# A change to a kernel

A Trainium2 kernel in Tile for eight cores. Each change is traced through the code before it is run; then its result is given, and at the end why.

## The inputs

From the reference program:

~~~python
D_MODEL = 2048
BATCH = 1
SEQ = 256
DEPTH = 1
HEAD_DIM = 128
A_HEADS = 12
DILATED_PATTERNS = ((128, 1), (512, 4), (2048, 16))
B_HEADS = 8
M_HEADS = 4
M_HEAD_DIM = 256
MEM_LEN = 256
A_WIDTH = A_HEADS * HEAD_DIM
B_WIDTH = B_HEADS * HEAD_DIM
M_WIDTH = M_HEADS * M_HEAD_DIM
N_BRANCH = 3
BLK = 128
REL_BUCKETS = 32
REL_MAX_DIST = 2048
EPS = 1e-6
IN_WIDTHS = (A_WIDTH, A_WIDTH, A_WIDTH, A_WIDTH,
             B_WIDTH, B_WIDTH, B_WIDTH, B_WIDTH, B_HEADS,
             M_WIDTH, M_WIDTH, N_BRANCH * D_MODEL)
IN_COLS = 4 * A_WIDTH + 4 * B_WIDTH + B_HEADS + 2 * M_WIDTH + N_BRANCH * D_MODEL
kernel_name = "hybrid_gated_dilated_fox_memory_block"
_drawn_inputs = setup_float32
def setup_float32(seed: int = 0) -> dict:
    key = jax.random.key(0)
    ks = jax.random.split(key, 20)
    f32 = jnp.float32
    def gain(k, shape):
        return 1.0 + 0.02 * jax.random.normal(k, shape, f32)
    return {
        "x": jax.random.normal(ks[0], (BATCH, SEQ, D_MODEL), f32),
        "mem": jax.random.normal(ks[1], (BATCH, MEM_LEN, D_MODEL), f32),
        "norm_g": gain(ks[2], (DEPTH, D_MODEL)),
        "mem_norm_g": gain(ks[3], (DEPTH, D_MODEL)),
        "w_in": jax.random.normal(ks[4], (DEPTH, D_MODEL, IN_COLS), f32) * D_MODEL ** -0.5,
        "b_forget": jnp.linspace(2.0, 6.0, B_HEADS, dtype=f32)[None]
                    + 0.1 * jax.random.normal(ks[5], (DEPTH, B_HEADS), f32),
        "b_gate": 0.02 * jax.random.normal(ks[6], (DEPTH, N_BRANCH, D_MODEL), f32),
        "rel_bias": 0.1 * jax.random.normal(ks[7], (REL_BUCKETS, A_HEADS), f32),
        "q_norm_a": gain(ks[8], (DEPTH, HEAD_DIM)),
        "k_norm_a": gain(ks[9], (DEPTH, HEAD_DIM)),
        "q_norm_b": gain(ks[10], (DEPTH, HEAD_DIM)),
        "k_norm_b": gain(ks[11], (DEPTH, HEAD_DIM)),
        "q_norm_m": gain(ks[12], (DEPTH, M_HEAD_DIM)),
        "k_norm_m": gain(ks[13], (DEPTH, M_HEAD_DIM)),
        "w_mem_kv": jax.random.normal(ks[14], (DEPTH, D_MODEL, 2 * M_WIDTH), f32) * D_MODEL ** -0.5,
        "w_proj_a": jax.random.normal(ks[15], (DEPTH, A_WIDTH, D_MODEL), f32) * A_WIDTH ** -0.5,
        "w_proj_b": jax.random.normal(ks[16], (DEPTH, B_WIDTH, D_MODEL), f32) * B_WIDTH ** -0.5,
        "w_proj_m": jax.random.normal(ks[17], (DEPTH, M_WIDTH, D_MODEL), f32) * M_WIDTH ** -0.5,
        "w_out": jax.random.normal(ks[18], (DEPTH, D_MODEL, D_MODEL), f32) * D_MODEL ** -0.5,
    }
def setup_float32(seed=0):
    import zlib
    import numpy as np
    out = dict(_drawn_inputs(seed))
    spreads = {}
    factors = {'norm_g': 8.0,
     'mem_norm_g': 8.0,
     'b_gate': 8.0,
     'rel_bias': 8.0,
     'q_norm_a': 8.0,
     'k_norm_a': 8.0,
     'q_norm_b': 8.0,
     'k_norm_b': 8.0,
     'q_norm_m': 8.0,
     'k_norm_m': 8.0}
    for name, (base, spread) in spreads.items():
        noise = np.random.default_rng([zlib.crc32(name.encode()), seed]).standard_normal(out[name].shape)
        drawn = base * np.exp(spread * noise) if base else spread * noise
        out[name] = __import__('jax').numpy.asarray(drawn.astype(out[name].dtype))
    for name, factor in factors.items():
        out[name] = (out[name] * factor).astype(out[name].dtype)
    return out
def setup_inputs():
    return {k: jnp.asarray(v).astype(jnp.bfloat16) for k, v in setup_float32(0).items()}
~~~

## The kernel

This version passes the check below.

~~~python
import math
import numpy as np
import ml_dtypes
from concourse import bass, mybir
from concourse.masks import make_identity
from concourse.replica_groups import get_cc_xor_peer_info
BF = mybir.dt.bfloat16
HF = mybir.dt.float16
F32 = mybir.dt.float32
ALU = mybir.AluOpType
ACTF = mybir.ActivationFunctionType
AX = mybir.AxisListType
GROUPS = [list(range(8))]
NEG = -1.0e30
MASK = -60000.0
EPS = 1e-6
KT = 16
def input_shard_spec():
    return {}
def _bias_basis():
    d = 255 - np.arange(512)
    dc = np.maximum(d, 1).astype(np.float32)
    large = 16 + (np.log(dc / np.float32(16)) / np.float32(math.log(128)) * 16).astype(np.int32)
    bucket = np.where(d < 16, np.maximum(d, 0), np.minimum(large, 31))
    m = ((d >= 0) & (d <= 128)).astype(int) + ((d >= 0) & (d % 4 == 0)) + ((d >= 0) & (d % 16 == 0))
    out = np.zeros((34, 512), np.float32)
    for y in range(512):
        if m[y] > 0:
            out[bucket[y], y] = 1.0
    ln = np.where(m > 0, np.log(np.maximum(m, 1)), NEG).astype(np.float32)
    hi = ln.astype(ml_dtypes.bfloat16).astype(np.float32)
    out[32] = hi
    out[33] = np.where(m > 0, ln - hi, 0.0)
    return out.astype(ml_dtypes.bfloat16)
def kernel(tc, ins, outs):
    nc = tc.nc
    out = outs[0][0]
    pid = nc.partition_id()
    r = pid % 2
    p = pid // 2
    x, mem = ins["x"][0], ins["mem"][0]
    w_in, w_kv = ins["w_in"][0], ins["w_mem_kv"][0]
    def inline(name, arr):
        return nc.inline_tensor(arr.view(np.uint8), name=name).bitcast(BF)
    j = np.arange(128)[:, None]
    k = np.arange(128)[None, :]
    flip_d = inline("c_flip", np.eye(128, dtype=np.float32)[::-1].astype(ml_dtypes.bfloat16))
    tri = np.stack([j <= k, np.where(k <= j, 0.0, NEG)], axis=1).astype(np.float32)
    tri_d = inline("c_tri", tri.reshape(128, 256).astype(ml_dtypes.bfloat16))
    oh_d = inline("c_oh", _bias_basis())
    scr_f = nc.dram_tensor("scr_f", [3, 384], HF)
    scr_r = nc.dram_tensor("scr_r", [256], F32)
    from contextlib import ExitStack
    PE, ACT, DVE, POOL, SP = (
        mybir.EngineType.PE,
        mybir.EngineType.Activation,
        mybir.EngineType.DVE,
        mybir.EngineType.Pool,
        mybir.EngineType.SP,
    )
    with ExitStack() as es:
        pool = es.enter_context(tc.sbuf_pool(name="sbuf", bufs=1))
        acc = es.enter_context(tc.psum_pool(name="acc", bufs=4))
        tpp = es.enter_context(tc.psum_pool(name="tpp", bufs=2))
        att = es.enter_context(tc.psum_pool(name="att", bufs=2))
        es.enter_context(tc.manual_schedule(engines={PE, ACT, DVE, POOL, SP}))
        gp = nc.gpsimd
        def new_acc():
            return acc.tile([128, 512], F32, name="acc", tag="acc")
        def new_acc_h():
            return acc.tile([128, 1024], HF, name="acch", tag="acc")
        def new_att_h():
            return att.tile([128, 1024], BF, name="atth", tag="att")
        def new_tp(dt):
            return tpp.tile([128, 512 if dt == F32 else 1024], dt, name="tp", tag="tp")
        def new_att():
            return att.tile([128, 512], F32, name="att", tag="att")
        wv = w_in.rearrange("(kt p) c -> p kt c", p=128)
        kvv = w_kv.rearrange("(kt p) c -> p kt c", p=128)
        xv = x.rearrange("(t p) c -> p t c", p=128)
        xs = pool.tile([128, 2, 2048], BF, name="xs")
        ms = pool.tile([32, 2048], BF, name="ms")
        msn = pool.tile([32, 2048], HF, name="msn")
        tri = pool.tile([128, 5, 128], BF, name="tri")
        flip = pool.tile([128, 128], BF, name="flip")
        xres = pool.tile([128, 2, 256], BF, name="xres")
        RING = 14
        PACE = 4
        FREE = 12
        SLOT = 2304
        flight = []
        st = dict(next=0, issued=0, used=0)
        def paced(inst):
            if len(flight) >= FREE + PACE:
                tc.add_manual_dep(
                    inst.ins,
                    flight[-PACE].ins.name,
                    mybir.DependencyInfo(mybir.DependencyClass.Sync, mybir.DependencyReason.DATA),
                    reason="pace the weight stream",
                )
            if st.get("after"):
                tc.add_manual_dep(
                    inst.ins,
                    st["after"].ins.name,
                    mybir.DependencyInfo(mybir.DependencyClass.Sync, mybir.DependencyReason.DATA),
                    reason="the broadcast goes first",
                )
            flight.append(inst)
        chunks = []
        loaded = {}
        def ring(nk, n, parts, late=0):
            chunks.append((nk, n, parts, late))
        def plain(f):
            chunks.append(f)
        def load_x(c, eng=nc.sync):
            paced(eng.dma_start(out=xs[:, :, c * 512 : (c + 1) * 512], in_=xv[:, :, c * 512 : (c + 1) * 512]))
        plain(lambda: load_x(0))
        offBF, offBS = r * 3072 + p * 256 + 6144, r * 1024 + p * 256 + 7168
        for c in range(4):
            if 0 < c < 3:
                plain(lambda c=c: load_x(c + 1))
            k0 = c * 4
            ring(
                4,
                512,
                [
                    (0, 256, lambda k0=k0: wv[:, k0 : k0 + 4, bass.ds(offBF, 256)]),
                    (256, 256, lambda k0=k0: wv[:, k0 : k0 + 4, bass.ds(offBS, 256)]),
                ],
            )
        plain(lambda: paced(nc.sync.dma_start(out=ms[:], in_=mem[bass.ds(pid * 32, 32), :])))
        offM = r * 1024 + p * 256 + 10240
        for h in range(2):
            ring(8, 264, [(0, 264, lambda h=h: wv[:, h * 8 : h * 8 + 8, bass.ds(offM, 264)])])
        plain(
            lambda: paced(
                nc.sync.dma_start(out=tri[:, 0:4:3, :], in_=tri_d[:, :].rearrange("p (a c) -> p a c", a=2))
            )
        )
        AK = ((0, 6), (6, 11), (11, 16))
        for off in (r * 4608 + p * 384, r * 1536 + p * 384 + 1536):
            for k0, k1 in AK:
                ring(k1 - k0, 384, [(0, 384, lambda k0=k0, k1=k1, off=off: wv[:, k0:k1, bass.ds(off, 384)])])
        for h in range(2):
            ring(8, 256, [(0, 256, lambda h=h: kvv[:, h * 8 : h * 8 + 8, bass.ds(r * 1024 + p * 256, 256)])])
        plain(lambda: paced(nc.sync.dma_start(out=flip[:], in_=flip_d[:, :])))
        for u in range(2):
            plain(
                lambda u=u: paced(
                    nc.sync.dma_start(
                        out=xres[:, :, u * 128 : u * 128 + 128], in_=xv[:, :, bass.ds(pid * 128 + u * 1024, 128)]
                    )
                )
            )
        GORD = (1, 0, 2)
        for b in GORD:
            for h in range(2):
                ring(
                    8,
                    256,
                    [(0, 256, lambda h=h, b=b: wv[:, h * 8 : h * 8 + 8, bass.ds(pid * 256 + (12296 + b * 2048), 256)])],
                )
        def wcols(name, k0, k1):
            return lambda: ins[name][0].rearrange("(kt p) c -> p kt c", p=128)[:, k0:k1, bass.ds(pid * 256, 256)]
        ring(8, 256, [(0, 256, wcols("w_proj_b", 0, 8))])
        ring(6, 256, [(0, 256, wcols("w_proj_a", 0, 6))])
        ring(6, 256, [(0, 256, wcols("w_proj_a", 6, 12))])
        ring(8, 256, [(0, 256, wcols("w_proj_m", 0, 8))])
        wo = ins["w_out"][0].rearrange("(kt p) c -> p kt c", p=128)
        for h in range(2):
            ring(
                8,
                256,
                [
                    (u * 128, 128, lambda h=h, u=u: wo[:, h * 8 : h * 8 + 8, bass.ds(pid * 128 + u * 1024, 128)])
                    for u in range(2)
                ],
                h,
            )
        held = []
        def want():
            st["used"] += 1
            prefetch()
            return loaded[st["used"] - 1]
        def prefetch():
            while st["next"] < len(chunks) and (st["issued"] < max(st["used"], 1) - 1 + RING or callable(chunks[st["next"]])):
                ch = chunks[st["next"]]
                st["next"] += 1
                if callable(ch):
                    ch()
                    continue
                nk, n, parts, late = ch
                tile = pool.tile([128, SLOT], BF, name="W", tag="W", bufs=RING)
                v = tile[:, 0 : nk * n].rearrange("p (k n) -> p k n", k=nk)
                cuts = (0, nk) if len(parts) > 1 else (0, nk // 2, nk)
                for i, (o, w, f) in enumerate(parts):
                    def load(o=o, w=w, f=f, v=v, cuts=cuts):
                        for k0, k1 in zip(cuts, cuts[1:]):
                            paced(nc.sync.dma_start(out=v[:, k0:k1, o : o + w], in_=f()[:, k0:k1, :]))
                    if i < len(parts) - late:
                        load()
                    else:
                        held.append(load)
                loaded[st["issued"]] = v
                st["issued"] += 1
        ident = pool.tile([128, 128], BF, name="ident")
        make_identity(nc, ident[:])
        sm = pool.tile([46, 128], BF, name="sm")
        nc.scalar.dma_start(out=sm[0:16, :], in_=ins["norm_g"][0].rearrange("(a b) -> a b", b=128))
        load_x(1, nc.scalar)
        nc.scalar.preload_act_table_set("natural_log_exp_and_others")
        tab = pool.tile([34, 12], BF, name="tab")
        gp.memset(tab[:], 1.0)
        gp.dma_start(out=tab[0:32, :], in_=ins["rel_bias"][:, :])
        oh = pool.tile([34, 384], BF, name="oh")
        gp.dma_start(out=oh[:], in_=oh_d[:, bass.ds(128 - r * 128, 384)])
        bfb = pool.tile([128, 8], BF, name="bfb")
        gp.dma_start(out=bfb[:], in_=ins["b_forget"][0].partition_broadcast(128))
        gp.dma_start(out=sm[32:33, :], in_=ins["q_norm_a"][:, :])
        gp.dma_start(out=sm[33:34, :], in_=ins["k_norm_a"][:, :])
        gp.dma_start(out=sm[34:35, :], in_=ins["q_norm_b"][:, :])
        gp.dma_start(out=sm[35:36, :], in_=ins["k_norm_b"][:, :])
        gp.dma_start(out=sm[36:38, :], in_=ins["q_norm_m"][0].rearrange("(a b) -> a b", b=128))
        gp.dma_start(out=sm[38:40, :], in_=ins["k_norm_m"][0].rearrange("(a b) -> a b", b=128))
        gp.dma_start(out=sm[16:32, :], in_=ins["mem_norm_g"][0].rearrange("(a b) -> a b", b=128))
        for b in range(3):
            gp.dma_start(
                out=sm[40 + 2 * b : 42 + 2 * b, :],
                in_=ins["b_gate"][0, b, bass.ds(pid * 256, 256)].rearrange("(j c) -> j c", c=128),
            )
        eF = pool.tile([128, 2, 2, 8, 128], BF, name="eF")
        gp.memset(eF[:, :, :, 1:, :], 0.0)
        for blk, val in ((1, 1.0), (2, 0.0), (4, NEG)):
            gp.memset(tri[:, blk, :], val)
        SC = 32.0
        eps_x = pool.tile([128, 1], F32, name="eps_x")
        nc.vector.memset(eps_x[:], EPS / SC / SC)
        eps_h = pool.tile([128, 1], F32, name="eps_h")
        nc.vector.memset(eps_h[:], EPS)
        warm = pool.tile([128, 512], BF, name="warm")
        nc.vector.memset(warm[:], 0.0)
        def rsqrt(name, ss, n, mul, eps):
            y = pool.tile([128, n], F32, name=f"rq_{name}")
            nc.scalar.activation(y[:], ss, ACTF.Ln, scale=mul, bias=eps[:])
            nc.scalar.activation(y[:], y[:], ACTF.Exp, scale=-0.5)
            return y
        wps = new_att()
        for _ in range(4):
            nc.tensor.matmul(wps[:], warm[:, 0:128], warm[:], start=True, stop=True)
        cols = pool.tile([128, 46], F32, name="cols")
        identh = pool.tile([128, 128], HF, name="identh")
        nc.vector.tensor_copy(identh[:], ident[:])
        junk = pool.tile([128, 2048], BF, name="junk")
        xT = pool.tile([128, KT, 256], HF, name="xT")
        mT = pool.tile([128, 256, KT], HF, name="mT")
        mT1 = pool.tile([128, 32, KT], HF, name="mT1")
        def transposed(k0, n):
            ps = new_tp(BF)
            if k0 == 0:
                small = new_att_h()
                nc.tensor.transpose(small[:, 0:16], sm[0:16, :], ident[0:16, 0:16])
                nc.vector.tensor_scalar(cols[:, 0:16], small[:, 0:16], 1.0 / SC, None, ALU.mult)
            v = ps[:].rearrange("p (k t) -> p k t", k=4)
            for kk in range(n):
                for t in range(2):
                    nc.tensor.transpose(
                        v[:, kk, t * 128 : t * 128 + 128],
                        xs[:, t, (k0 + kk) * 128 : (k0 + kk) * 128 + 128],
                        ident[:],
                    )
            w = 1 if k0 == 0 else 2
            for kk in range(0, n, w):
                k = k0 + kk
                g = cols[:, k : k + w].unsqueeze(2).to_broadcast([128, w, 256])
                nc.vector.tensor_tensor(xT[:, k : k + w, :], v[:, kk : kk + w], g, ALU.mult)
        G = {
            "a": pool.tile([128, 7, 384], HF, name="G_a"),
            "b": pool.tile([128, 7, 256], HF, name="G_b"),
            "m": pool.tile([128, 7, 256], HF, name="G_m"),
        }
        slotF = [0, 6]
        slotS = [1, 2]
        def evac(eng, dst, src, rs):
            if eng == "v":
                nc.vector.tensor_scalar(dst, src, rs, None, ALU.mult)
            else:
                nc.scalar.activation(dst, src, ACTF.Copy, scale=rs)
        def slot(nm, s):
            return G[nm][:, s, :]
        def exchange(nm):
            g = G[nm]
            with tc.collective(
                replica_groups=GROUPS, shared_outs=[g[:, 3:6, :]], sems=1, alternate_barrier_sems=True
            ) as cc:
                (recv,) = cc.sems
                for arm in tc.SwitchCoreId([mybir.EngineType.Pool], n=128):
                    peer = get_cc_xor_peer_info(arm.logical, 1, node_id_4=arm.node_id_4)
                    rr = arm.logical % 2
                    m = peer.peer_dma_mask
                    kw = dict(remote_sem=recv, pid=peer.peer_pid, routing_id=peer.peer_routing_id, dma_engine_mask=m)
                    cc.remote_dma(g[:, 3, :], g[:, 6 - 6 * rr, :], **kw)
                    cc.remote_dma(g[:, 4:6, :], g[:, 1:3, :], **kw)
                    cc.wait_inc(recv, 2 * m.bit_count(), acquire=[g[:, 3:6, :]])
        def broadcast(dst, src):
            with tc.collective(replica_groups=GROUPS, shared_outs=[dst], sems=1) as cc:
                inc = cc.remote_dma_broadcast_einops(dst, src, remote_sem=cc.sems[0], repeat="R p f -> S p R f")
                cc.wait_inc(cc.sems[0], inc, acquire=[dst])
        frow = pool.tile([3, 384], HF, name="frow")
        T_A = pool.tile([128, 3, 256], HF, name="T_A")
        def bias_a():
            psf = new_att()
            tabm = pool.tile([34, 3], BF, name="tabm")
            nc.vector.tensor_copy(tabm[:], tab[:, bass.ds(p * 3, 3)])
            nc.tensor.matmul(psf[0:3, 0:384], tabm[:], oh[:], start=True, stop=True)
            nc.vector.tensor_scalar(frow[:], psf[0:3, 0:384], MASK, None, ALU.max)
        aB = [new_acc() for _ in range(2)]
        ssx = pool.tile([128, 2, 4], F32, name="ssx")
        def x_chunk(c):
            if c == 0:
                transposed(0, 2)
                transposed(2, 2)
            else:
                transposed(4 * c, 4)
            for t in range(2):
                nc.scalar.activation(
                    junk[:, 0:512], xs[:, t, c * 512 : c * 512 + 512], ACTF.Square, accum_out=ssx[:, t, c : c + 1]
                )
        def b_cols(W, c, n0, n1):
            for kk in range(4):
                for t in range(2):
                    nc.tensor.matmul(
                        aB[t][:, n0:n1],
                        xT[:, c * 4 + kk, t * 128 : t * 128 + 128],
                        W[:, kk, n0:n1],
                        start=c == 0 and kk == 0 and n0 == 0,
                        stop=c == 3 and kk == 3,
                    )
        ssm = pool.tile([32, 1], F32, name="ssm")
        rsm = pool.tile([32, 1], F32, name="rsm")
        def mem_stats():
            nc.scalar.activation(junk[0:32, :], ms[:], ACTF.Square, accum_out=ssm[:])
            nc.scalar.activation(rsm[:], ssm[:], ACTF.Ln, scale=1.0 / 2048, bias=eps_h[0:32, :])
            nc.scalar.activation(rsm[:], rsm[:], ACTF.Exp, scale=-0.5)
        def mem_transpose():
            ps = new_tp(HF)
            for kt in range(KT):
                nc.tensor.transpose(
                    ps[:, kt * 32 : kt * 32 + 32], msn[:, kt * 128 : kt * 128 + 128], identh[0:32, 0:32]
                )
            nc.vector.tensor_tensor(
                mT1[:].rearrange("p t k -> p k t"),
                ps[:, 0:512].rearrange("p (k t) -> p k t", k=KT),
                cols[:, 16:32].unsqueeze(2).to_broadcast([128, KT, 32]),
                ALU.mult,
            )
        prefetch()
        x_chunk(0)
        W = want()
        b_cols(W, 0, 0, 256)
        x_chunk(1)
        b_cols(W, 0, 256, 512)
        x_chunk(2)
        W = want()
        b_cols(W, 1, 0, 256)
        b_cols(W, 1, 256, 512)
        x_chunk(3)
        W = want()
        b_cols(W, 2, 0, 256)
        b_cols(W, 2, 256, 512)
        ssx2 = pool.tile([128, 2], F32, name="ssx2")
        nc.vector.tensor_reduce(ssx2[:], ssx[:], AX.X, ALU.add)
        rs_x = rsqrt("x", ssx2[:], 2, 1.0 / 2048 / SC / SC, eps_x)
        mem_stats()
        bias_a()
        b_cols(want(), 3, 0, 512)
        for t in range(2):
            evac("v", slot("b", slotF[t]), aB[t][:, 0:256], rs_x[:, t : t + 1])
            evac("s", slot("b", slotS[t]), aB[t][:, 256:512], rs_x[:, t : t + 1])
        nc.vector.tensor_scalar(msn[:], ms[:], rsm[:], None, ALU.mult)
        exchange("b")
        gp.dma_start(out=scr_f[:, :], in_=frow[:])
        gp.dma_start(out=scr_r[:].rearrange("(t p) -> p t", p=128), in_=rs_x[:])
        def small_vectors():
            pst = new_tp(BF)
            nc.tensor.transpose(pst[:, 0:46], sm[:, :], ident[0:46, 0:46])
            nc.vector.tensor_scalar(cols[:, 16:32], pst[:, 16:32], 1.0 / SC, None, ALU.mult)
            nc.vector.tensor_copy(cols[:, 32:46], pst[:, 32:46])
            for i, (a, b, s) in enumerate(((32, 33, 128), (34, 35, 128), (36, 38, 256), (37, 39, 256))):
                nc.vector.scalar_tensor_tensor(
                    gqk[:, i : i + 1], cols[:, a : a + 1], 1.0 / math.sqrt(s), cols[:, b : b + 1], ALU.mult, ALU.mult
                )
            nc.vector.tensor_scalar(bgh[:], cols[:, 40:46], 0.5, None, ALU.mult)
        gqk = pool.tile([128, 4], F32, name="gqk")
        bgh = pool.tile([128, 6], F32, name="bgh")
        rbc = pool.tile([128, 256], F32, name="rbc")
        lfe = pool.tile([128, 8, 16], HF, name="lfe")
        T_B = pool.tile([128, 2, 256], F32, name="T_B")
        def bias_b():
            lfm = pool.tile([128, 2, 2], HF, name="lfm")
            lfe0 = lfe[:, 0, :].rearrange("p (t h) -> p t h", t=2)
            nc.vector.tensor_copy(lfm[:], lfe0[:, :, bass.ds(p * 2, 2)])
            mk = tri[:].rearrange("p b c -> p (b c)")[:, bass.ds(384 - r * 128, 256)]
            psc = new_att()
            for i in range(2):
                for t in range(2):
                    nc.tensor.matmul(
                        psc[:, i * 256 + t * 128 : i * 256 + 256],
                        lfm[:, t, i : i + 1].to_broadcast([128, 128]),
                        tri[:, 0 : 2 - t, :],
                        start=t == 0,
                        stop=t == 1,
                    )
            nc.vector.tensor_tensor(
                T_B[:],
                mk.unsqueeze(1).to_broadcast([128, 2, 256]),
                psc[:].rearrange("p (h k) -> p h k", h=2),
                ALU.subtract,
            )
        everyO = {
            "a": pool.tile([128, 8, 3, 128], BF, name="eO_a"),
            "b": pool.tile([128, 8, 2, 128], BF, name="eO_b"),
            "m": pool.tile([128, 8, 2, 128], BF, name="eO_m"),
        }
        sent = {}
        coll = {}
        def send(dst, src, i):
            return coll["cc"].remote_dma_broadcast_einops(
                dst, src, remote_sem=coll["cc"].sems[i], repeat="R p f -> S p R f"
            )
        def attention(nm):
            g = G[nm]
            nch = 3 if nm == "a" else 2
            n = nch * 128
            nh = 1 if nm == "m" else nch
            dh = n // nh
            dk = dh // 128
            sq = pool.tile([128, 3 * n], HF, name="sq", tag="sq")
            gf = g[:, bass.ds(r * 3, 3), :].rearrange("p s n -> p (s n)")
            gz = g[:, bass.ds(r * 3 + 3, 1), :].squeeze(1)
            sqs = 1.0 / 64
            nc.scalar.activation(sq[:], gf, ACTF.Square, scale=sqs)
            V = pool.tile([128, 2, n], HF, name=f"V_{nm}")
            nc.vector.tensor_copy(V[:], g[:, bass.ds(4 - r * 3, 2), :])
            yield
            ss = pool.tile([128, 3 * nh], F32, name=f"ssh_{nm}")
            nc.vector.tensor_reduce(ss[:], sq[:].rearrange("p (g d) -> p g d", d=dh), AX.X, ALU.add)
            rs = rsqrt(nm, ss[:], 3 * nh, 1.0 / dh / sqs / sqs, eps_h)
            yield
            kn = pool.tile([128, 3, n], HF, name=f"kn_{nm}")
            nc.vector.tensor_tensor(
                kn[:].rearrange("p s (h d) -> p (s h) d", d=dh),
                gf.rearrange("p (g d) -> p g d", d=dh),
                rs[:].unsqueeze(2).to_broadcast([128, 3 * nh, dh]),
                ALU.mult,
            )
            yield
            gi = {"a": 0, "b": 1, "m": 2}[nm]
            qT = pool.tile([128, nch, 128], HF, name=f"qT_{nm}")
            kT = pool.tile([128, nch, 256], HF, name=f"kT_{nm}")
            ps = new_acc_h() if nm == "m" else new_tp(HF)
            for c in range(nch):
                nc.tensor.transpose(ps[:, c * 128 : c * 128 + 128], kn[:, 0, c * 128 : c * 128 + 128], identh[:])
            if nm == "m":
                for c in range(2):
                    nc.vector.tensor_scalar(
                        qT[:, c, :], ps[:, c * 128 : c * 128 + 128], gqk[:, gi + c : gi + c + 1], None, ALU.mult
                    )
            else:
                nc.vector.tensor_scalar(
                    qT[:].rearrange("p c q -> p (c q)"), ps[:, 0:n], gqk[:, gi : gi + 1], None, ALU.mult
                )
            ps = new_acc_h() if nm == "m" else new_tp(HF)
            for c in range(nch):
                for t in range(2):
                    nc.tensor.transpose(
                        ps[:, c * 256 + t * 128 : c * 256 + t * 128 + 128],
                        kn[:, 1 + t, c * 128 : c * 128 + 128],
                        identh[:],
                    )
            nc.scalar.copy(kT[:].rearrange("p c q -> p (c q)"), ps[:, 0 : 2 * n])
            yield
            th = pool.tile([128, n], F32, name="th", tag="th", bufs=2)
            nc.vector.tensor_scalar(th[:], gz, -80.0, None, ALU.max)
            nc.scalar.activation(th[:], th[:], ACTF.Exp, scale=-1.0)
            nc.scalar.activation(th[:], th[:], ACTF.Ln, bias=1.0)
            nc.scalar.activation(th[:], th[:], ACTF.Exp, scale=-1.0)
            yield
            P = pool.tile([128, nh * 256], HF, name=f"P_{nm}")
            den = pool.tile([128, nh], F32, name=f"den_{nm}")
            mx = pool.tile([128, nh], F32, name=f"mx_{nm}")
            srcs = []
            for h0 in range(0, nh, 2):
                hs = list(range(h0, min(h0 + 2, nh)))
                m = len(hs)
                S = new_att()
                for i, h in enumerate(hs):
                    if nm == "a":
                        nc.tensor.matmul(
                            S[:, i * 256 : i * 256 + 256], flip[:], T_A[:, h, :], start=True, stop=False
                        )
                    for c in range(dk):
                        nc.tensor.matmul(
                            S[:, i * 256 : i * 256 + 256],
                            qT[:, h * dk + c, :],
                            kT[:, h * dk + c, :],
                            start=c == 0 and nm != "a",
                            stop=c == dk - 1,
                        )
                Sv = S[:, 0 : m * 256].rearrange("p (h k) -> p h k", h=m)
                src = S
                if nm == "b":
                    src = pool.tile([128, 512], F32, name="sb")
                    sv = src[:].rearrange("p (h k) -> p h k", h=2)
                    nc.vector.tensor_tensor(sv, Sv, T_B[:], ALU.add)
                    Sv = sv
                nc.vector.tensor_reduce(mx[:, h0 : h0 + m], Sv, AX.X, ALU.max, negate=True)
                srcs.append((hs, src))
            yield
            for hs, src in srcs:
                for i, h in enumerate(hs):
                    nc.scalar.activation(
                        P[:, h * 256 : h * 256 + 256],
                        src[:, i * 256 : i * 256 + 256],
                        ACTF.Exp,
                        bias=mx[:, h : h + 1],
                        accum_out=den[:, h : h + 1],
                    )
            yield
            ps = new_tp(HF)
            for i in range(2 * nh):
                nc.tensor.transpose(ps[:, i * 128 : i * 128 + 128], P[:, i * 128 : i * 128 + 128], identh[:])
            PT = pool.tile([128, nh * 256], HF, name=f"PT_{nm}")
            if nh < 3:
                nc.vector.tensor_copy(PT[:], ps[:, 0 : nh * 256])
            else:
                nc.vector.tensor_copy(PT[:, 0:256], ps[:, 0:256])
                nc.scalar.copy(PT[:, 256 : nh * 256], ps[:, 256 : nh * 256])
            rd = pool.tile([128, nh], F32, name=f"rd_{nm}")
            nc.vector.reciprocal(rd[:], den[:])
            sz = pool.tile([128, n], F32, name=f"sz_{nm}")
            nc.vector.tensor_tensor(sz[:], th[:], gz, ALU.mult)
            yield
            O = new_att()
            for h in range(nh):
                for t in range(2):
                    nc.tensor.matmul(
                        O[:, h * dh : h * dh + dh],
                        PT[:, h * 256 + t * 128 : h * 256 + t * 128 + 128],
                        V[:, t, h * dh : h * dh + dh],
                        start=t == 0,
                        stop=t == 1,
                    )
            og = pool.tile([128, n], BF, name=f"og_{nm}")
            for h in range(nh):
                sl = slice(h * dh, h * dh + dh)
                nc.vector.scalar_tensor_tensor(og[:, sl], O[:, sl], rd[:, h : h + 1], sz[:, sl], ALU.mult, ALU.mult)
            yield
            ps = new_tp(BF)
            for c in range(nch):
                nc.tensor.transpose(ps[:, c * 128 : c * 128 + 128], og[:, c * 128 : c * 128 + 128], ident[:])
            oT = pool.tile([128, n], BF, name=f"oT_{nm}")
            done = nc.vector.tensor_copy(oT[:], ps[:, 0:n])
            if nm == "m":
                st["after"] = done
                for load in held:
                    load()
            dst = everyO[nm][:].rearrange("p r c q -> p r (c q)")
            if nm == "b":
                broadcast(dst, oT[:])
            else:
                sent[nm] = send(dst, oT[:], "am".index(nm))
            yield
        def proj_a(s):
            aA = [new_acc() for _ in range(2)]
            for k0, k1 in AK:
                W = want()
                for kt in range(k0, k1):
                    for t in range(2):
                        nc.tensor.matmul(
                            aA[t][:, 0:384],
                            xT[:, kt, t * 128 : t * 128 + 128],
                            W[:, kt - k0, :],
                            start=kt == 0,
                            stop=kt == KT - 1,
                        )
                    if kt % 2 and kt != KT - 1:
                        yield
            for t in range(2):
                evac("vs"[t], slot("a", (slotF, slotS)[s][t]), aA[t][:, 0:384], rs_x[:, t : t + 1])
            yield
        def proj_kv():
            aK = [new_acc() for _ in range(2)]
            for h in range(2):
                W = want()
                for kk in range(8):
                    kt = h * 8 + kk
                    for t in range(2):
                        nc.tensor.matmul(
                            aK[t][:, 0:256],
                            mT[:, t * 128 : t * 128 + 128, kt],
                            W[:, kk, :],
                            start=kt == 0,
                            stop=kt == KT - 1,
                        )
                    if kk == 3:
                        yield
                if h == 0:
                    yield
            for t in range(2):
                evac("s", slot("m", slotS[t]), aK[t][:, 0:256], SC)
            exchange("m")
            yield
        gth = pool.tile([128, 3, 2, 256], BF, name="gth")
        gss = {}
        def gates():
            for b in GORD:
                pg = new_acc()
                for h in range(2):
                    W = want()
                    for q in range(2):
                        for kk in range(q * 4, q * 4 + 4):
                            kt = h * 8 + kk
                            for jj in range(2):
                                nc.tensor.matmul(
                                    pg[:, jj * 256 : jj * 256 + 256],
                                    W[:, kk, jj * 128 : jj * 128 + 128],
                                    xT[:, kt, :],
                                    start=kt == 0 and jj == 0,
                                    stop=kt == KT - 1 and jj == 1,
                                )
                        if not (h == 1 and q == 1):
                            yield
                gs = pool.tile([128, 2, 256], F32, name=f"gs{b}")
                gss[b] = gs
                nc.vector.tensor_tensor(
                    gs[:],
                    pg[:].rearrange("p (j t) -> p j t", j=2),
                    rbc[:].unsqueeze(1).to_broadcast([128, 2, 256]),
                    ALU.mult,
                )
                yield
        def gate_tanh(b):
            for jj in range(2):
                nc.scalar.activation(
                    gth[:, b, jj, :], gss[b][:, jj, :], ACTF.Tanh, scale=0.5, bias=bgh[:, 2 * b + jj : 2 * b + jj + 1]
                )
        aM = [new_acc() for _ in range(2)]
        for h in range(2):
            W = want()
            for kk in range(8):
                kt = h * 8 + kk
                for t in range(2):
                    nc.tensor.matmul(
                        aM[t][:, 0:264],
                        xT[:, kt, t * 128 : t * 128 + 128],
                        W[:, kk, :],
                        start=kt == 0,
                        stop=kt == KT - 1,
                    )
            if h == 0:
                small_vectors()
                mem_transpose()
        at = {nm: attention(nm) for nm in "bam"}
        next(at["b"])
        next(at["b"])
        ff = pool.tile([128, 2, 8], F32, name="ff")
        for t in range(2):
            nc.vector.scalar_tensor_tensor(
                ff[:, t, :], aM[t][:, 0:8], rs_x[:, t : t + 1], bfb[:], ALU.mult, ALU.add
            )
        fa = pool.tile([128, 2, 8], F32, name="fa")
        nc.vector.scalar_tensor_tensor(fa[:], ff[:], -1.0, ff[:], ALU.mult, ALU.max)
        next(at["b"])
        nc.scalar.activation(fa[:], fa[:], ACTF.Exp, scale=-1.0)
        nc.scalar.activation(fa[:], fa[:], ACTF.Ln, bias=1.0)
        for t in range(2):
            evac("s", slot("m", slotF[t]), aM[t][:, 8:264], rs_x[:, t : t + 1])
        lfb = pool.tile([128, 2, 8], HF, name="lfb")
        nc.vector.scalar_tensor_tensor(lfb[:], ff[:], 0.0, fa[:], ALU.min, ALU.subtract)
        dmT = mT[:].rearrange("p (r t) k -> p r (t k)", r=8)
        with tc.collective(replica_groups=GROUPS, shared_outs=[lfe[:], dmT], sems=2) as cc:
            inc = [
                cc.remote_dma_broadcast_einops(d, v, remote_sem=cc.sems[i], repeat="R p f -> S p R f")
                for i, (d, v) in enumerate(
                    ((lfe[:], lfb[:].rearrange("p t h -> p (t h)")), (dmT, mT1[:].rearrange("p t k -> p (t k)")))
                )
            ]
            for i, d in enumerate((lfe[:], dmT)):
                cc.wait_inc(cc.sems[i], inc[i], acquire=[d])
        gp.dma_start(out=rbc[:], in_=scr_r[:].partition_broadcast(128))
        gp.dma_start(out=T_A[:], in_=bass.AP(scr_f, 0, [[1, 128], [384, 3], [1, 256]]))
        def step(g):
            next(g, None)
        fa0, fa1 = proj_a(0), proj_a(1)
        kv = proj_kv()
        gt = gates()
        def play(score):
            for o in score.split():
                if o in "bam":
                    step(at[o])
                elif o[0] == "t":
                    gate_tanh(int(o[1]))
                else:
                    {"0": lambda: step(fa0), "1": lambda: step(fa1), "k": lambda: step(kv), "g": lambda: step(gt),
                     "B": bias_b, "X": lambda: exchange("a")}[o]()
        play("0 0 b b 0 0 0 B b b 0 0 0 1 b 1 b 1 b 1 1 1 1 1 X")
        play("k k a k k a g a g g g m a a g m a m a g g m a m g m a m g")
        with tc.collective(
            replica_groups=GROUPS, shared_outs=[everyO["a"][:], everyO["m"][:]], sems=2
        ) as coll["cc"]:
            play("m a g m g m g")
            for i, nm in enumerate("am"):
                coll["cc"].wait_inc(coll["cc"].sems[i], sent[nm], acquire=[everyO[nm][:]])
        W_p = {"b": [want()], "a": [want(), want()], "m": [want()]}
        W_o = [want(), want()]
        eM0 = pool.tile([128, 8, 256], BF, name="eM0")
        eM1 = [pool.tile([128, 8, 128], BF, name=f"eM1{jj}") for jj in range(2)]
        mgT = pool.tile([128, 2, 2, 128], BF, name="mgT")
        def project(nm, t, jj, pu, o):
            nch = 3 if nm == "a" else 2
            for k in range(4 * nch):
                w = W_p[nm][k // 6] if nm == "a" else W_p[nm][0]
                nc.tensor.matmul(
                    pu[:, o : o + 128],
                    w[:, k % 6 if nm == "a" else k, jj * 128 : jj * 128 + 128],
                    everyO[nm][:, 2 * (k // nch) + t, k % nch, :],
                    start=k == 0,
                    stop=k == 4 * nch - 1,
                )
        part = pool.tile([128, 2, 2, 128], F32, name="part")
        def gated(nm, t, j0, j1, pu):
            d = pool.tile([128, j1 - j0, 128], F32, name=f"mp_{nm}{t}{j0}")
            nc.vector.scalar_tensor_tensor(
                d[:],
                gth[:, "abm".index(nm), j0:j1, t * 128 : t * 128 + 128],
                1.0,
                pu[:, 0 : (j1 - j0) * 128].rearrange("p (j q) -> p j q", q=128),
                ALU.add,
                ALU.mult,
            )
            return d
        def branch_b(t):
            pu = new_acc()
            for jj in range(2):
                project("b", t, jj, pu, jj * 128)
            nc.vector.scalar_tensor_tensor(
                part[:, :, t],
                gth[:, 1, :, t * 128 : t * 128 + 128],
                1.0,
                pu[:, 0:256].rearrange("p (j q) -> p j q", j=2),
                ALU.add,
                ALU.mult,
            )
        def branch_a(t):
            pu = new_acc()
            for jj in range(2):
                project("a", t, jj, pu, jj * 128)
            d = gated("a", t, 0, 2, pu)
            nc.vector.tensor_tensor(part[:, :, t], part[:, :, t], d[:], ALU.add)
        def branch_m(t, j0, j1):
            pu = new_acc() if t == 0 else new_tp(F32)
            for jj in range(j0, j1):
                project("m", t, jj, pu, (jj - j0) * 128)
            d = gated("m", t, j0, j1, pu)
            nc.vector.tensor_tensor(mgT[:, t, j0:j1], part[:, j0:j1, t], d[:], ALU.add)
        play("t1 t0 t2")
        for g in (gt, at["a"], at["m"]):
            for _ in g:
                pass
        dsts = [eM0[:], eM1[0][:], eM1[1][:]]
        PIECES = ((0, 0), (0, 1), (1, 0), (1, 1))
        fin = pool.tile([128, 2, 256], BF, name="fin")
        def out_proj(t, u):
            po = new_att()
            ks = [(c, jj) for jj in range(2) for c in range(8)]
            for i, (c, jj) in enumerate(ks):
                lhs = eM0[:, c, jj * 128 : jj * 128 + 128] if t == 0 else eM1[jj][:, c, :]
                k = c * 2 + jj
                nc.tensor.matmul(
                    po[:, 0:128],
                    lhs,
                    W_o[k // 8][:, k % 8, u * 128 : u * 128 + 128],
                    start=i == 0,
                    stop=i == KT - 1,
                )
            sl = slice(u * 128, u * 128 + 128)
            nc.vector.scalar_tensor_tensor(fin[:, t, sl], po[:, 0:128], 0.5, xres[:, t, sl], ALU.mult, ALU.add)
            nc.vector.tensor_copy(eF[:, t, u, 0, :], fin[:, t, sl])
        with tc.collective(
            replica_groups=GROUPS, shared_outs=dsts + [eF[:, :, :, 1:, :]], sems=7, alternate_barrier_sems=True
        ) as cc:
            incs = []
            for i, (t, j0, j1) in enumerate(((0, 0, 2), (1, 0, 1), (1, 1, 2))):
                if j0 == 0:
                    branch_b(t)
                    branch_a(t)
                branch_m(t, j0, j1)
                incs.append(
                    cc.remote_dma_broadcast_einops(
                        dsts[i],
                        mgT[:, t, j0:j1].rearrange("p j q -> p (j q)"),
                        remote_sem=cc.sems[i],
                        repeat="R p f -> S p R f",
                    )
                )
            for i in range(3):
                cc.wait_inc(cc.sems[i], incs[i], acquire=[dsts[i]])
            for t, u in PIECES:
                out_proj(t, u)
            for arm in tc.SwitchCoreId([mybir.EngineType.Pool], n=128):
                rr = arm.logical % 8
                if rr:
                    peer = get_cc_xor_peer_info(arm.logical, rr, node_id_4=arm.node_id_4)
                    for i, (t, u) in enumerate(PIECES):
                        cc.remote_dma(
                            eF[:, t, u, rr, :],
                            fin[:, t, u * 128 : u * 128 + 128],
                            remote_sem=cc.sems[3 + i],
                            pid=peer.peer_pid,
                            routing_id=peer.peer_routing_id,
                            dma_engine_mask=peer.peer_dma_mask,
                        )
                else:
                    n = sum(
                        get_cc_xor_peer_info(arm.logical + q, q, node_id_4=arm.node_id_4).peer_dma_mask.bit_count()
                        for q in range(1, 8)
                    )
                    for i, (t, u) in enumerate(PIECES):
                        cc.wait_inc(cc.sems[3 + i], n, acquire=[eF[:, t, u, 1:, :]])
        with tc.If(pid == 0):
            for t, u in PIECES:
                nc.sync.dma_start(
                    out=out[t * 128 : t * 128 + 128, u * 1024 : u * 1024 + 1024],
                    in_=eF[:, t, u].rearrange("p r c -> p (r c)"),
                )
~~~

## The check

Each version is built for the chip and then run in the instruction-level simulator with its race detector on. The run must end, and the outputs must be finite and agree with the reference within bounds. A version can fail by a data race, a semaphore race, a deadlock, NaN or inf, wrong values, a read of memory that it has not written, or a refusal by the build. The simulator fills memory that was never written with NaN and refuses most reads of bytes that still belong to an earlier tile. Tile gives a tile its slot at its first write; tiles of one tag take their slots in the order in which the code first writes them, while other ready work may be reordered; a deadlock over slots is found when the kernel is built.

## Change 1, to the kernel above

~~~diff
--- before.py
+++ after.py
@@ -42,11 +42,6 @@
     w_in, w_kv = ins["w_in"][0], ins["w_mem_kv"][0]
     def inline(name, arr):
         return nc.inline_tensor(arr.view(np.uint8), name=name).bitcast(BF)
-    j = np.arange(128)[:, None]
-    k = np.arange(128)[None, :]
-    flip_d = inline("c_flip", np.eye(128, dtype=np.float32)[::-1].astype(ml_dtypes.bfloat16))
-    tri = np.stack([j <= k, np.where(k <= j, 0.0, NEG)], axis=1).astype(np.float32)
-    tri_d = inline("c_tri", tri.reshape(128, 256).astype(ml_dtypes.bfloat16))
     oh_d = inline("c_oh", _bias_basis())
     scr_f = nc.dram_tensor("scr_f", [3, 384], HF)
     scr_r = nc.dram_tensor("scr_r", [256], F32)
@@ -132,26 +127,12 @@
         offM = r * 1024 + p * 256 + 10240
         for h in range(2):
             ring(8, 264, [(0, 264, lambda h=h: wv[:, h * 8 : h * 8 + 8, bass.ds(offM, 264)])])
-        plain(
-            lambda: paced(
-                nc.sync.dma_start(out=tri[:, 0:4:3, :], in_=tri_d[:, :].rearrange("p (a c) -> p a c", a=2))
-            )
-        )
         AK = ((0, 6), (6, 11), (11, 16))
         for off in (r * 4608 + p * 384, r * 1536 + p * 384 + 1536):
             for k0, k1 in AK:
                 ring(k1 - k0, 384, [(0, 384, lambda k0=k0, k1=k1, off=off: wv[:, k0:k1, bass.ds(off, 384)])])
         for h in range(2):
             ring(8, 256, [(0, 256, lambda h=h: kvv[:, h * 8 : h * 8 + 8, bass.ds(r * 1024 + p * 256, 256)])])
-        plain(lambda: paced(nc.sync.dma_start(out=flip[:], in_=flip_d[:, :])))
-        for u in range(2):
-            plain(
-                lambda u=u: paced(
-                    nc.sync.dma_start(
-                        out=xres[:, :, u * 128 : u * 128 + 128], in_=xv[:, :, bass.ds(pid * 128 + u * 1024, 128)]
-                    )
-                )
-            )
         GORD = (1, 0, 2)
         for b in GORD:
             for h in range(2):
@@ -230,8 +211,28 @@
             )
         eF = pool.tile([128, 2, 2, 8, 128], BF, name="eF")
         gp.memset(eF[:, :, :, 1:, :], 0.0)
-        for blk, val in ((1, 1.0), (2, 0.0), (4, NEG)):
+        for blk, val in ((0, 1.0), (1, 1.0), (2, 0.0), (3, 0.0), (4, NEG)):
             gp.memset(tri[:, blk, :], val)
+        for blk, sign, val in ((0, -1, 0.0), (3, 1, NEG)):
+            gp.affine_select(
+                out=tri[:, blk, :],
+                in_=tri[:, blk, :],
+                compare_op=ALU.is_ge,
+                fill=val,
+                base=0,
+                pattern=[[-sign, 128]],
+                channel_multiplier=sign,
+            )
+        gp.memset(flip[:], 0.0)
+        gp.affine_select(
+            out=flip[:],
+            in_=flip[:],
+            compare_op=ALU.not_equal,
+            fill=1.0,
+            base=-127,
+            pattern=[[1, 128]],
+            channel_multiplier=1,
+        )
         SC = 32.0
         eps_x = pool.tile([128, 1], F32, name="eps_x")
         nc.vector.memset(eps_x[:], EPS / SC / SC)
@@ -691,6 +692,8 @@
         gp.dma_start(out=T_A[:], in_=bass.AP(scr_f, 0, [[1, 128], [384, 3], [1, 256]]))
         def step(g):
             next(g, None)
+        for u in range(2):
+            gp.tensor_copy(xres[:, :, u * 128 : u * 128 + 128], xs[:, :, bass.ds(pid * 128 + u * 1024, 128)])
         fa0, fa1 = proj_a(0), proj_a(1)
         kv = proj_kv()
         gt = gates()
~~~

### Trace

1. The hunks in order.
   - Hunk 1 drops `flip_d`, `tri`/`tri_d` (the DRAM constants) and the numpy index names `j`, `k`.
   - Hunk 2 drops three groups of `plain` DMAs: `tri[:, 0:4:3, :]`, `flip`, and `xres` (two pieces). The `chunks` list and the `flight` list get shorter by four entries.
   - Hunk 3 adds Pool memsets of `tri` blocks 0 and 3, two `affine_select` calls on `tri`, and a memset plus `affine_select` on `flip`.
   - Hunk 4 adds two Pool `tensor_copy` instructions from `xs` to `xres` at a runtime offset, after the `T_A` DMA and before `proj_a` is created.

2. Removed names. `flip_d` and `tri_d` were used only in the removed DMAs. The numpy `tri` was shadowed by `tri = pool.tile([128, 5, 128], BF, name="tri")`. The outer `j` and `k` were used in the removed expressions; later, `k = k0 + kk` in `transposed` and `k = c * 2 + jj` in `out_proj` are local, and `project` has its own loop `k`. No NameError follows.

3. `tri` block 0. The old value was `j <= k`, with j the partition and k the column: 1.0 where k - j >= 0. The new call has sign -1, so pattern `[[1, 128]]`, channel_multiplier -1, base 0. The affine value is -j + k. `is_ge` keeps the input 1.0 where k - j >= 0 and fills 0.0 elsewhere. Equal to the old.

4. `tri` block 3. The old array is stacked on axis 1 as (128, 2, 128), reshaped to 256 columns; part 1 goes to block 3 through the slice 0:4:3 = {0, 3}. Its value is 0 where k <= j, NEG elsewhere. The new call has sign 1: pattern `[[-1, 128]]`, channel_multiplier 1, value j - k, kept as 0.0 where j >= k, filled with NEG otherwise. Equal. NEG as bf16 rounds the same way as block 4's memset within any bound that matters, since it only masks.

5. `flip`. The old value was `eye[::-1]`: 1 where j + k = 127. The new affine value is -127 + j + k, `not_equal` to 0 keeps 0.0, and fills 1.0 where j + k = 127. Equal. Is `affine_select` legal on Pool with bf16 in place? The printed lines do not show its builder; `make_identity(nc, ident[:])` is likewise unseen. The operands are SBUF, same shape [128, 128], and element-for-element in place on one core's own partitions. The Trainium skill's note on Pool cores warns only about partitions a different core wrote; here each partition reads its own.

6. Order of memset, select and consumers. Under `manual_schedule` the order is written order, and Tile tracks RAW/WAW to place semaphores. Consumers of `tri`: `bias_b`, reading `tri[:, 0 : 2 - t, :]` and the `mk` slice at 384 - r*128, 256 columns. For r=0 that is columns 384..639 (blocks 3, 4); for r=1 256..511 (blocks 2, 3). Blocks 2 and 4 have memsets. For t=0 blocks 0 and 1 are read: 1 <= k triangle and ones. All written before the read. `flip` is read in the S matmul of `attention("a")`, much later.

7. Pace dependencies. `paced` uses `flight[-PACE]` once `len(flight) >= 16`. Fewer entries shift which DMA each one follows, but the edge always points back to an already issued DMA on the sync queue. Could this produce a cycle? `flight[-4]` is earlier on the same queue, so the edge is backward. Its slot wait is the same as before: ring chunk i reuses the slot of chunk i-14.

8. Issue position of ring loads. `prefetch` issues while `issued < max(used,1) - 1 + 14`, or the next entry is callable. Removing callables changes none of the ring counts: used=1 gives issued up to 14. Chunks: 4 (B) + 2 (M) + 6 (A) + 2 (kv) = 14, then `flip`/`xres` callables, then gates. With used=0 and 1 the limit is 14, so all four B through kv issue in the first `prefetch()`. The first gate chunk goes at used=2. The same as before, without the trailing callables. The late `held` loads still depend on `st["after"]`; unaffected.

9. The `xres` copies. Old source: `xv[:, :, pid*128 + u*1024 : +128]`. New source: `xs[:, :, same]`. `xs` is [128, 2, 2048], loaded by four `load_x` pieces covering columns 0..2047 with `xs[:, :, c*512...] = xv[...]`. For pid=7, u=1: 896 + 1024 = 1920, end 2048. In bounds. All four pieces exist: `load_x(0)` plain, `load_x(1, nc.scalar)`, `load_x(2)`, `load_x(3)` from `c + 1` at c=1, 2. Content identical, both bf16.

10. Is anything else written into `xs` later? `xs` is read by transposes and by Square activations into `junk`; no writer after the loads. It is a bufs=1 tile with its own name tag, so no later tile takes its bytes. Is its lifetime extended past a release? Its slot is not shared, so no allocation waits on it.

11. Does a Pool instruction with a runtime offset work? `nc.vector.tensor_copy(tabm[:], tab[:, bass.ds(p * 3, 3)])` uses such an offset on DVE with `p` derived from `partition_id`. `pid` at Pool is used in `gp.dma_start(... bass.ds(pid * 256, 256))`, so the register value exists on Pool. The source view is [128, 2, 128], destination [128, 2, 128]. The offset is on the free dimension, as dim 0 steps one row.

12. Does the dependency tracking see the dynamic source? A register-held slice must be treated as some range of `xs`; the writes to `xs` were consumed by PE and ACT, and the Pool copy needs waits on the four load semaphores. Tile tracks the access history. `attention` reads `g[:, bass.ds(r * 3, 3), :]` the same way after writes by a collective, and needs the same ordering. Closed by Tile's role of making every semaphore.

13. Pool order around collectives. The copies stand after the `lfe`/`dmT` collective block and after the two Pool DMAs, and before `exchange("a")`. They are outside any `with tc.collective`. Their waits are on early loads that precede everything, so Pool cannot stall on something that waits for Pool. The early memsets and selects sit before `broadcast`/`exchange("b")`, and wait on nothing but earlier Pool work. No cycle.

14. `xres` consumer: `out_proj` reads `xres[:, t, sl]` on DVE, `in1` of the scalar_tensor_tensor. A Pool writer to a DVE reader needs a semaphore, which Tile places. `fin[:, t, sl]` columns u*128 match the column pieces u. Both copies complete the tile: 2 x 128 = 256.

15. DVE and Pool port sharing, per the Trainium skill's SBUF page, is an exclusive lock with blocking only, so speed alone changes. SBUF growth is nil: no new tile appears.

16. Weighing. No changed value differs, no removed wait was needed by other instructions, and no new wait points forward. The riskiest new access is the Pool copy from `xs` at a runtime offset; the line that closes it is `plain(lambda c=c: load_x(c + 1))` together with `load_x(0)` and `load_x(1, nc.scalar)`, which write every column well before. The remaining risk is whether the builder takes `affine_select` in this form with `not_equal` and `is_ge`, which the printed lines do not settle. The forecast is a pass.

Verdict before the run: it passes the check (chance of passing: 88 in 100).

### Result

The version passed the check.

## Why change 1 passed

A near version read memory that it had not written, or went out of bounds:

~~~text
concourse.bass_interp.WorkerFailure: Worker process crashed during simulation: 1 (exit code 1), 2 (exit code 1), 3 (exit code 1), 4 (exit code 1), 5 (exit code 1), 6 (exit code 1), 7 (exit code 1), 8 (exit code 1)
Worker 1 raised RuntimeError: Attempt to read data for sbuf tensor xs_115 (id: 6) accessed memory that's uninitialized
(The other workers' errors are in this exception's `raised`, and on stderr.)
~~~

From that version to this one:

~~~diff
--- before.py
+++ after.py
@@ -234,6 +234,4 @@
             channel_multiplier=1,
         )
-        for u in range(2):
-            gp.tensor_copy(xres[:, :, u * 128 : u * 128 + 128], xs[:, :, bass.ds(pid * 128 + u * 1024, 128)])
         SC = 32.0
         eps_x = pool.tile([128, 1], F32, name="eps_x")
@@ -695,4 +693,6 @@
         def step(g):
             next(g, None)
+        for u in range(2):
+            gp.tensor_copy(xres[:, :, u * 128 : u * 128 + 128], xs[:, :, bass.ds(pid * 128 + u * 1024, 128)])
         fa0, fa1 = proj_a(0), proj_a(1)
         kv = proj_kv()
~~~

The dangerous access is the Pool copy `gp.tensor_copy(xres[...], xs[:, :, bass.ds(pid * 128 + u * 1024, 128)])`. Tile derives dependencies from the accesses in the order the code records them, so a read is ordered behind a write only if that write was recorded first. Building the `chunks` list records nothing: `load_x(0)`, `load_x(2)` and `load_x(3)` are deferred by `plain` and run inside the first `prefetch()`. Its limit is 14 ring loads, and those three callables stand before the fourth ring entry, so all of them are recorded there. Only `load_x(1, nc.scalar)` is recorded directly.

In this version the copies follow `prefetch()`, so all 2048 columns of `xs` have recorded writers.

The near version put the copies before `SC = 32.0`, ahead of `prefetch()`. Only columns 512 to 1023 had a recorded writer. Piece u=1 always reads within 1024 to 2047, so every core meets unwritten bytes, which fits the crash of all eight workers and "uninitialized" for `xs_115`. The message names the tensor, not the instruction; the copy is the reader, since it is the only read of `xs` that the near version records ahead of `prefetch()`, and moving it is the only difference. The rule comes from Tile's access tracking and the code, and the message agrees with it.

The trace in hindsight. The forecast was right. Steps 8, 9 and 16 decided it together: the first `prefetch()` issues the queued entries, four pieces cover columns 0 to 2047, and they are written "well before" the copy. The trace never quoted the `prefetch()` call as the line that must precede the copy, though step 8 counted what it issues. No step that bears on the result is false; step 6 only miswrites the triangle of block 0 as `1 <= k`, where step 3 rightly has `j <= k`. Steps 5 and 12 rested on unseen builder behaviour, `affine_select` and tracking of a runtime slice; the pass settles that the build accepts both and that the simulator finds no race, and nothing about a chip.

To carry over. When a DRAM load is replaced by an on-chip copy from a tile whose loads sit in deferred callables, check that the call which runs those callables stands before the copy, for every column any core reads.
